# A change to a kernel

A Trainium2 kernel in Tile. Each change is traced through the code before it is run; then its result is given, and at the end why.

## The inputs

From the reference program:

~~~python
D_MODEL = 1024
BATCH = 1
SEQ = 256
DEPTH = 2
DEC_BATCH = 1
DEC_SEQ = 1024
PAST_LEN = 512
GRID_W = 64
N_REC = (DEPTH + 1) // 2
N_ATT = DEPTH // 2
POOL_WIDTH = D_MODEL // 2
POOL_WINDOWS = (2, 4, 8, 16)
POOL_GROUPS = len(POOL_WINDOWS)
POOL_GROUP_DIM = POOL_WIDTH // POOL_GROUPS
REC_WIDTH = D_MODEL // 2
REC_HEAD_DIM = 128
REC_HEADS = REC_WIDTH // REC_HEAD_DIM
CHUNK = 16
REC_IN_WIDTH = 2 * POOL_WIDTH + 5 * REC_WIDTH
REC_OUT_IN = POOL_WIDTH + REC_WIDTH
ATT_HEAD_DIM = 128
ATT_HEADS = D_MODEL // ATT_HEAD_DIM
ATT_KV_HEADS = 2
ATT_WIDTH = ATT_HEADS * ATT_HEAD_DIM
KV_WIDTH = ATT_KV_HEADS * ATT_HEAD_DIM
ATT_IN_WIDTH = 2 * ATT_WIDTH + 2 * KV_WIDTH
AXIS_DIM = ATT_HEAD_DIM // 2
Q_BLOCK = 128
ROPE_THETA = 10000.0
EPS = 1e-6
F_MIN = 1e-6
kernel_name = "hybrid_pool_hgrn2_gqa_prefix_diffusion_step"
_drawn_inputs = setup_inputs
def setup_inputs(seed: int = 0) -> dict:
    key = jax.random.key(seed)
    ks = jax.random.split(key, 21)
    f32 = jnp.float32
    def nrm(k, shape, scale):
        return jax.random.normal(k, shape, f32) * scale
    D = D_MODEL
    return {
        "x_prompt": nrm(ks[0], (BATCH, SEQ, D), 1.0),
        "x_sample": nrm(ks[1], (DEC_BATCH, DEC_SEQ, D), 1.0),
        "c": nrm(ks[2], (DEC_BATCH, D), 1.0),
        "state_hgrn": nrm(ks[3], (DEC_BATCH, N_REC, 2, REC_HEADS, REC_HEAD_DIM, REC_HEAD_DIM), 0.5),
        "cache_k": nrm(ks[4], (DEC_BATCH, N_ATT, PAST_LEN, ATT_KV_HEADS, ATT_HEAD_DIM), 1.0),
        "cache_v": nrm(ks[5], (DEC_BATCH, N_ATT, PAST_LEN, ATT_KV_HEADS, ATT_HEAD_DIM), 1.0),
        "c_ctx": nrm(ks[6], (D,), 1.0),
        "ada_w": nrm(ks[7], (DEPTH, D, 3 * D), 0.5 * D ** -0.5),
        "ada_b": nrm(ks[8], (DEPTH, 3 * D), 0.02),
        "norm_pre": 1.0 + nrm(ks[9], (DEPTH, D), 0.05),
        "norm_post": 1.0 + nrm(ks[10], (DEPTH, D), 0.05),
        "rec_w_in": nrm(ks[11], (N_REC, D, REC_IN_WIDTH), D ** -0.5),
        "rec_lb_logits": nrm(ks[12], (N_REC, 2, REC_WIDTH), 0.1),
        "rec_head_norm": 1.0 + nrm(ks[13], (N_REC, REC_HEAD_DIM), 0.05),
        "pool_w": nrm(ks[14], (N_REC, POOL_GROUPS, POOL_GROUP_DIM, POOL_GROUP_DIM), POOL_GROUP_DIM ** -0.5),
        "pool_scale": 1.0 + nrm(ks[15], (N_REC, POOL_WIDTH), 0.05),
        "rec_w_out": nrm(ks[16], (N_REC, REC_OUT_IN, D), REC_OUT_IN ** -0.5),
        "att_w_in": nrm(ks[17], (N_ATT, D, ATT_IN_WIDTH), D ** -0.5),
        "att_q_norm": 1.0 + nrm(ks[18], (N_ATT, ATT_HEAD_DIM), 0.05),
        "att_k_norm": 1.0 + nrm(ks[19], (N_ATT, ATT_HEAD_DIM), 0.05),
        "att_w_out": nrm(ks[20], (N_ATT, ATT_WIDTH, D), ATT_WIDTH ** -0.5),
    }
def setup_inputs(seed=0):
    import zlib
    import numpy as np
    out = dict(_drawn_inputs(seed))
    spreads = {}
    factors = {'state_hgrn': 8.0,
     'norm_post': 2.858,
     'rec_head_norm': 4.735,
     'pool_scale': 5.469,
     'att_q_norm': 8.0}
    for name, (base, spread) in spreads.items():
        noise = np.random.default_rng([zlib.crc32(name.encode()), seed]).standard_normal(out[name].shape)
        drawn = base * np.exp(spread * noise) if base else spread * noise
        out[name] = __import__('jax').numpy.asarray(drawn.astype(out[name].dtype))
    for name, factor in factors.items():
        out[name] = (out[name] * factor).astype(out[name].dtype)
    return out
~~~

## The kernel

This version passes the check below. Parts that the changes do not touch are left out, as marked.

~~~python
from contextlib import ExitStack
import concourse.bass as bass
import concourse.tile as tile
from concourse import mybir
from concourse._compat import with_exitstack
F32 = mybir.dt.float32
F32R = mybir.dt.float32r
I32 = mybir.dt.int32
U8 = mybir.dt.uint8
AF = mybir.ActivationFunctionType
ALU = mybir.AluOpType
AX = mybir.AxisListType
PSUM = bass.MemoryType.PSUM
DRAM = bass.MemoryType.DRAM
P = 128
D = 1024
KC = D // P
LAT = 1024
CTX = 256
TILES = ((0, 512), (512, 512), (1024, 256))
EPS = 1e-6
F_MIN = 1e-6
WINDOWS = (2, 4, 8, 16)
HEADS = 4
LEVELS = (1, 2, 4, 8, 16, 32, 64)
QHEADS = 8
HD = 128
PAST = 512
SCALE = HD ** -0.5
WPRI = 3000
CAT_US = 2.0
CAT_D = 6.0
RES_US = 2.0
MID_PB = 5
MID_P0 = 5
MID_A2 = 10
MID_PRI = 300
FPRI2 = 2000
POST_US = 3.2
FIN_ORDER = (((0,), range(8)), ((1, 2), range(3)), ((1,), range(3, 8)), ((2,), range(3, 8)))
WXB = 10
FPRI = 300
KD_US = 5.0
ROPE_US = 14.0
LEV_US = 7.0
MOD_US = 6.0
RSQRT_SEED = float(0x5F3759DF)
# ... lines 48 to 54 left out
):
    nc = tc.nc
    V, A, G, T = nc.vector, nc.scalar, nc.gpsimd, nc.tensor
    dma = nc.sync.dma_start
    cp = ctx.enter_context(tc.tile_pool(name="cp", bufs=1))
    dp = ctx.enter_context(tc.tile_pool(name="dp", bufs=1, space=DRAM))
    def const(name, src, shape):
        t = cp.tile(shape, F32, tag=name, name=name)
        dma(t, src)
        return t
# ... lines 65 to 70 left out
    def later(name, src, shape):
        t = cp.tile(shape, F32, tag=name, name=name)
        late_consts.append((t, src))
        return t
    post = later("post", npost, [P, 2, KC])
    hn = later("hn", hnorm, [P, 1])
    ps_t = later("ps_t", pool_s, [P, 4])
    inv_d = cp.tile([P, 1], F32, tag="inv_d", name="inv_d")
    V.memset(inv_d, 1.0 / D)
    one_c = cp.tile([P, 1], F32, tag="one_c", name="one_c")
    V.memset(one_c, 1.0)
    inv_h = cp.tile([P, 1], F32, tag="inv_h", name="inv_h")
    V.memset(inv_h, 1.0 / P)
    sil_c = cp.tile([P, KC, 2], F32, tag="sil_c", name="sil_c")
    A.activation(sil_c, c_raw, AF.Sigmoid)
    V.tensor_tensor(sil_c, sil_c, c_raw, op=ALU.mult)
    lo_b = cp.tile([P, 8], F32, tag="lo_b", name="lo_b")
    one_lo = cp.tile([P, 8], F32, tag="one_lo", name="one_lo")
    def lower_bounds():
        e = cp.tile([P, 8], F32, tag="lb_e", name="lb_e")
        r = cp.tile([P, 8], F32, tag="lb_r", name="lb_r")
        V.tensor_tensor(e, lbt, lbt, op=ALU.subtract)
        A.activation(e, e, AF.Exp)
        V.reciprocal(r, e)
        V.tensor_tensor(e, e, r, op=ALU.mult)
        V.tensor_tensor(lo_b, e, e, op=ALU.subtract)
        V.tensor_scalar(lo_b, lo_b, 0.0, 1.0, op0=ALU.max, op1=ALU.min)
        V.tensor_scalar(one_lo, lo_b, -1.0, 1.0, op0=ALU.mult, op1=ALU.add)
    mod = [cp.tile([P, 24, 2], F32, tag=f"mod{l}", name=f"mod{l}") for l in range(2)]
    a_pre = [cp.tile([P, KC, 2], F32, tag=f"apre{l}", name=f"apre{l}") for l in range(2)]
    g_post = [cp.tile([P, KC, 2], F32, tag=f"gpost{l}", name=f"gpost{l}") for l in range(2)]
    cat_d = [
        [[dp.tile([P, n], F32, tag=f"cat{l}_{k}_{i}", name=f"cat{l}_{k}_{i}") for i, (_, n) in enumerate(TILES)]
         for k in range(KC)] for l in range(2)
    ]
    x1_d = [[dp.tile([P, n], F32, tag=f"x1_{k}_{i}", name=f"x1_{k}_{i}") for i, (_, n) in enumerate(TILES)] for k in range(KC)]
    g_d = [[dp.tile([P, n], F32, tag=f"g_{k}_{i}", name=f"g_{k}_{i}") for i, (_, n) in enumerate(TILES)] for k in range(KC)]
    q_d = [[dp.tile([P, n], F32, tag=f"q_{k}_{i}", name=f"q_{k}_{i}") for i, (_, n) in enumerate(TILES)] for k in range(KC)]
    small = ctx.enter_context(tc.tile_pool(name="small", bufs=3))
    def rsqrt_cols(src, n, scale):
        v = small.tile([P, 16], F32, tag="rs_v", name="rs_v")[:, :n]
        V.tensor_scalar(v, src, scale, EPS, op0=ALU.mult, op1=ALU.add)
        i = small.tile([P, 16], I32, tag="rs_i", name="rs_i")[:, :n]
        t = small.tile([P, 16], F32, tag="rs_t", name="rs_t")[:, :n]
        y = small.tile([P, 16], F32, tag="rs_y", name="rs_y", bufs=4)[:, :n]
        V.tensor_scalar(i, v.bitcast(I32), 1, None, op0=ALU.logical_shift_right)
# ... lines 117 to 122 left out
    def channel_rstd(sq, n, inv, ps_sm, ps_bc, bc_tag):
        nch = n // P
        pc = ps_sm.tile([P, 16], F32, tag="sm", name="pc")[:, :nch]
        for c in range(nch):
            T.matmul(pc[:, c : c + 1], sq[:, c * P : (c + 1) * P], inv, start=True, stop=True)
        y = rsqrt_cols(pc, nch, 1.0)
        return row_bcast(y, nch, ps_bc, bc_tag)
    def row_bcast(cols, nch, ps_bc, bc_tag):
        pb = ps_bc.tile([P, 512], F32, tag=bc_tag, name="pb")
        for c in range(nch):
            T.matmul(pb[:, c * P : (c + 1) * P], cols[:, c : c + 1].to_broadcast([P, P]), ident, start=True, stop=True)
        return pb
    def mod_bias(l, jb, pm):
        V.tensor_tensor(
            mod[l][:, 4 * jb : 4 * jb + 4, :], pm,
            adab[:, l, 4 * jb : 4 * jb + 4].unsqueeze(2).to_broadcast([P, 4, 2]), op=ALU.add)
    def ada_tile(l, jb, k, pool, tag, bufs):
        raw = pool.tile([P, 512], F32, tag=tag, name="ada_raw", bufs=bufs)
        dma(raw, ada[l, k * P : (k + 1) * P, jb * 512 : (jb + 1) * 512])
        return raw
    def mod_block_pe(l, jb, raws, pool, ps_big, big_tag, ps_sm):
        pr = ps_big.tile([P, 512], F32, tag=big_tag, name="mod_row")[:2]
        for k in range(KC):
            T.matmul(pr, sil_c[:, k, :], raws(k), start=(k == 0), stop=(k == KC - 1))
        row = pool.tile([2, 512], F32, tag="mrow", name="mrow")
        A.copy(row, pr)
        pm = ps_sm.tile([P, 16], F32, tag="sm", name="pm")[:, :8].rearrange("p (j s) -> p j s", s=2)
        for j in range(4):
            T.matmul(pm[:, j, :], row[:, j * P : (j + 1) * P], ident[:2, :2], start=True, stop=True)
        mod_bias(l, jb, pm)
    def mod_block_dve(l, jb, raws, acc_tile, ps_sm):
        acc = [acc_tile(s) for s in range(2)]
        for k in range(KC):
            raw = raws(k)
            for s in range(2):
                if k == 0:
                    V.tensor_scalar(acc[s], raw, sil_c[:, k, s : s + 1], None, op0=ALU.mult)
                else:
                    V.scalar_tensor_tensor(acc[s], raw, sil_c[:, k, s : s + 1], acc[s], op0=ALU.mult, op1=ALU.add)
        mod_cols(l, jb, acc, ps_sm)
    def mod_block_act(l, jb, raws, acc_tile, tmp_tile, ps_sm):
        acc = [acc_tile(s) for s in range(2)]
        for k in range(KC):
            raw = raws(k)
            for s in range(2):
                dst = acc[s] if k == 0 else tmp_tile()
                A.activation(dst, raw, AF.Copy, scale=sil_c[:, k, s : s + 1])
                if k:
                    G.tensor_tensor(acc[s], acc[s], dst, op=ALU.add)
        mod_cols(l, jb, acc, ps_sm)
    def mod_cols(l, jb, acc, ps_sm):
        pm = ps_sm.tile([P, 16], F32, tag="sm", name="pm")[:, :8].rearrange("p (j s) -> p j s", s=2)
        for j in range(4):
            for s in range(2):
                T.matmul(pm[:, j, s : s + 1], acc[s][:, j * P : (j + 1) * P], one_c, start=True, stop=True)
        mod_bias(l, jb, pm)
    def mod_pre(l, kb):
        k = slice(4 * kb, 4 * kb + 4)
        V.scalar_tensor_tensor(
            a_pre[l][:, k, :], mod[l][:, KC + 4 * kb : KC + 4 * kb + 4, :], 1.0,
            pre[:, l, k].unsqueeze(2).to_broadcast([P, 4, 2]), op0=ALU.add, op1=ALU.mult)
    def mod_post(l):
        V.tensor_tensor(
            g_post[l], mod[l][:, 2 * KC :, :], post[:, l, :].unsqueeze(2).to_broadcast([P, KC, 2]), op=ALU.mult)
    def seq_of(i):
        return 0 if i < 2 else 1
    def prenorm_stats(l, i, xs, tp, ps_sm, ps_bc, bc_tag):
        n = TILES[i][1]
        acc = tp.tile([P, 512], F32, tag="acc", name="acc")[:, :n]
        for k in range(KC):
            if k == 0:
                A.activation(acc, xs[k], AF.Square)
            else:
                sq = tp.tile([P, 512], F32, tag="sq", name="sq")[:, :n]
                A.activation(sq, xs[k], AF.Square)
                G.tensor_tensor(acc, acc, sq, op=ALU.add)
        return channel_rstd(acc, n, inv_d, ps_sm, ps_bc, bc_tag)
    def prenorm_apply(l, i, xs, pb, hh, hl, tp, ks=range(KC)):
        n = TILES[i][1]
        s = seq_of(i)
        for k in ks:
            t = tp.tile([P, 512], F32, tag="ht", name="ht")[:, :n]
            V.scalar_tensor_tensor(t, xs[k], a_pre[l][:, k, s : s + 1], pb[:, :n], op0=ALU.mult, op1=ALU.mult)
            A.activation(hh[k], t, AF.Identity, bias=mod[l][:, k, s : s + 1])
            V.scalar_tensor_tensor(hl[k], t, mod[l][:, k, s : s + 1], hh[k].bitcast(F32), op0=ALU.add, op1=ALU.subtract)
    def alloc_h(pool, l, lazy=False):
        def high_slot(i, k, dtype=F32R):
            return pool.tile([P, TILES[i][1]], dtype, tag=f"hh{i}_{k}", name=f"hh{l}_{i}_{k}")
        hh = [[None if lazy else high_slot(i, k) for k in range(KC)] for i in range(len(TILES))]
        hl = [[None] * KC for _ in TILES]
        def low_slot(i, k, dtype):
            return pool.tile([P, TILES[i][1]], dtype, tag=f"hl{i}_{k}", name=f"hl{l}_{i}_{k}")
        return hh, hl, low_slot, high_slot
    wp = ctx.enter_context(tc.tile_pool(name="wp", bufs=1))
    def raw_w(src, name="w_raw"):
        raw = wp.tile([P, 512], F32, tag="wr", name=name, bufs=3)
        dma(raw, src)
        return raw
    def w_pair():
        return [wp.tile([P, 512], F32R, tag="wx", name=n, bufs=WXB) for n in ("w_hi", "w_lo")]
    def split_w(raw, act_hi=False, lo_eng=None, slots=w_pair):
        hi, lo = slots()
        if act_hi:
            A.copy(hi, raw)
        else:
            G.tensor_scalar(hi, raw, 1.0, 0.0, op0=ALU.mult, op1=ALU.add)
        (lo_eng or G).tensor_tensor(lo, raw, hi.bitcast(F32), op=ALU.subtract)
        return hi, lo
    hp0_cm = tc.tile_pool(name="hp0", bufs=1)
    hp0 = hp0_cm.__enter__()
    hh, hl, low0, _ = alloc_h(hp0, 0)
    class Issue:
        def __init__(self):
            self.clock = 0.0
            self.tasks = []
            self.fills = []
        def spend(self, us):
            self.clock += us
        def spawn(self, prio, gen, delay=0.0):
            self.tasks.append([self.clock + delay, prio, gen])
        def run(self):
            while self.tasks or self.fills:
# ... lines 245 to 267 left out
    def mm(out, lhsT, rhs, start, stop):
        T.matmul(out, lhsT, rhs, start=start, stop=stop)
        n = 1
        for x in out.shape[1:]:
            n *= x
        iss.spend(max(n, 256) / 2370.0 if lhsT.dtype == F32R else max(n, 128) / 600.0)
    def transpose(out, src):
        T.transpose(out, src, ident)
        iss.spend(0.11)
    def load_w(src, pri=WPRI, **kw):
        wh, wl = [], []
        for half in range(2):
            with tc.high_priority(offset=pri):
                raw = raw_w(src[:, half * 512 : (half + 1) * 512])
                hi, lo = split_w(raw, **kw)
            wh += [hi[:, k * P : (k + 1) * P] for k in range(4)]
            wl += [lo[:, k * P : (k + 1) * P] for k in range(4)]
        return wh, wl
    def proj_fill(pool, name, i, w, rh, rl, done):
        n = TILES[i][1]
        ps = pool.tile([P, 512], F32, tag="pj", name=name)[:, :n]
        for k in range(KC):
            mm(ps, w[0][k], rh[k], k == 0, False)
            mm(ps, w[0][k], rl[k], False, False)
            mm(ps, w[1][k], rh[k], False, k == KC - 1)
            if k < KC - 1:
                yield 0
        done(ps)
        yield 0
    def chunk_fills(chunks, load, first=None):
        w = first[0] if first else load(chunks[0][0])
        for j, (src, cond, tiles) in enumerate(chunks):
            while not cond():
                yield "blocked"
            nxt = load(chunks[j + 1][0]) if j + 1 < len(chunks) else None
            for make in tiles:
                yield from make(w)
            w = nxt
    iss = Issue()
    ch, cl = [[[None] * KC for _ in TILES] for _ in range(2)]
    def cat_split(i, k, raw, lo_eng):
        n = TILES[i][1]
        ch[i][k] = hp0.tile([P, n], F32R, tag=f"hh{i}_{k}", name=f"ch{i}_{k}")
        cl[i][k] = hp0.tile([P, n], F32R, tag=f"hl{i}_{k}", name=f"cl{i}_{k}")
        A.copy(ch[i][k], raw)
        lo_eng.tensor_tensor(cl[i][k], raw, ch[i][k].bitcast(F32), op=ALU.subtract)
    cat_raw, w_mid = [], []
    def phase_a(es):
        ent = es.enter_context
        rp = ent(tc.tile_pool(name="ra", bufs=1, reuse_waits="tile"))
        pj = ent(tc.tile_pool(name="a_pj", bufs=3, space=PSUM, reuse_waits="tile"))
        lv = ent(tc.tile_pool(name="a_lv", bufs=2, space=PSUM, reuse_waits="tile"))
        ms = ent(tc.tile_pool(name="a_ms", bufs=2, space=PSUM, reuse_waits="tile"))
        sm = ent(tc.tile_pool(name="a_sm", bufs=1, space=PSUM, reuse_waits="tile"))
        pw_t = rp.tile([P, 4, P], F32, tag="pw", name="pw_t")
        edge = rp.tile([P, 4, 16], F32, tag="edge", name="edge")
        masks = rp.tile([P, 7, P], U8, tag="masks", name="masks")
        ORDER = (1, 0, 2)
        seen = set()
        def has(*keys):
            return lambda: all(k in seen for k in keys)
        def r1(tag, i):
            return rp.tile([P, TILES[i][1]], F32, tag=f"{tag}_{i}", name=f"{tag}_{i}")
        def r2(tag, i):
            return rp.tile([P, 2, TILES[i][1]], F32, tag=f"{tag}_{i}", name=f"{tag}_{i}")
        def silu_evac(ps, out):
            A.activation(out, ps, AF.Sigmoid)
            V.tensor_tensor(out, ps, out, op=ALU.mult)
        def halves(ap, h):
            v = ap.rearrange("p (b two h) -> p b two h", two=2, h=h)
            return v[:, :, 0, :], v[:, :, 1, :]
        def cut(t, off, ln, lev):
            x = t[:, 0, off : off + ln]
            gap = t.ap[1][0]
            return bass.AP(x.tensor, x.offset, [list(x.ap[0]), [2 * lev, ln // (2 * lev)], [lev + gap, 2], [1, lev]])
        Q, F, VT, GT, GP, U, GOT = {}, {}, {}, {}, {}, {}, {}
        def levels(h, i):
# ... lines 345 to 358 left out
            pl = lv.tile([P, 512], F32, tag="lv", name="lv_d")[:, :n]
# ... lines 360 to 364 left out
            def kcopy(lev):
                kc = r1("KC", i)
                A.copy(kc.rearrange("p (b two h) -> p b two h", two=2, h=lev), cut(k2, 0, n, lev))
                return kc
            kc = kcopy(1)
            yield 1.0
            for li, lev in enumerate(LEVELS):
                pl = lv.tile([P, 512], F32, tag="lv", name=f"lv_{lev}")[:, :n]
# ... lines 373 to 394 left out
                else:
                    t2 = small.tile([P, 2, 4], F32, tag="tot", name="tot", bufs=6)[:, :, :nb]
# ... lines 397 to 407 left out
        def vtrans(h, i):
            n = TILES[i][1]
            yield 1.0
            vt = VT[i]
            pt = ms.tile([P, 512], F32, tag="ms", name="vtp")[:, :n]
            for c in range(n // P):
                transpose(pt[:, c * P : (c + 1) * P], vt[:, c * P : (c + 1) * P])
            A.copy(vt, pt)
            seen.add(("v", h, i))
        def s_tile(tag):
            return rp.tile([P, P], F32, tag=tag, name=tag, bufs=6 if tag == "SF" else 9)
        def step(s_prev, a_col, u, tag):
            s_new = s_tile(tag)
            with tc.high_priority(offset=FPRI):
                if s_prev is None:
                    V.tensor_copy(s_new, u)
                else:
                    V.scalar_tensor_tensor(s_new, s_prev, a_col, u, op0=ALU.mult, op1=ALU.add)
            return s_new
        def out(h, i, sf, sb):
# ... lines 428 to 434 left out
            po = ms.tile([P, 512], F32, tag="ms", name="po")[:, :n]
# ... lines 436 to 444 left out
            sq = rp.tile([P, 512], F32, tag="sq", name="sq", bufs=2)[:, :n]
# ... lines 446 to 450 left out
            pc = sm.tile([P, 16], F32, tag="sm", name="pc")[:, :nch]
# ... lines 452 to 457 left out
            pb = ms.tile([P, 512], F32, tag="ms", name="pb")[:, :n]
# ... lines 459 to 464 left out
        def finish(h):
# ... lines 466 to 473 left out
            def update(i, d):
# ... lines 475 to 477 left out
                pt = ms.tile([P, 512], F32, tag="ms", name="kt_p")[:, :n]
# ... lines 479 to 481 left out
                kt = rp.tile([P, 512], F32, tag="kt", name="kt", bufs=2)[:, :n]
# ... lines 483 to 485 left out
                pu = ms.tile([P, 512], F32, tag="ms", name="u_p")[:, :n]
# ... lines 487 to 490 left out
            def chunk(u, c):
                return u[:, c * P : (c + 1) * P]
            def back(i, u):
                for c in range(3, -1, -1):
                    cc = 4 * i + c
                    if cc > 0:
                        sb[cc - 1] = step(sb[cc], GOT[h, i][3][:, 1, c : c + 1], chunk(u, c), "SB")
            def fwd(i, u):
                for c in range(4):
                    cc = 4 * i + c
                    if cc < 7:
                        sf[cc + 1] = step(sf[cc], GOT[h, i][3][:, 0, c : c + 1], chunk(u, c), "SF")
# ... lines 503 to 505 left out
            uf1 = rp.tile([P, 512], F32, tag="UF", name="UF")
# ... lines 507 to 528 left out
        LOFF = 8
        COFF = LAT + 24
        UW = LAT + CTX + 32
        pos = (LOFF, LOFF + 512, COFF)
        def pool_tail(g):
# ... lines 534 to 537 left out
            for i in (0, 1, 2):
# ... lines 539 to 541 left out
                while st_ < w:
                    span -= st_
                    b = rp.tile([P, 528], F32, tag=f"pb{tog}", name=f"pb{tog}")[:, :span]
# ... lines 545 to 551 left out
                d = rp.tile([P, 528], F32, tag=f"pb{tog}", name="pd")[:, :n]
# ... lines 553 to 558 left out
                pp = ms.tile([P, 512], F32, tag="ms", name="pp")[:, :n]
# ... lines 560 to 566 left out
        MENG = V
        AENG = {mybir.EngineType.PE}
        def modulations():
            for l, jb in ((0, 4), (0, 5), (1, 2), (1, 0), (1, 3), (1, 1), (1, 4), (1, 5)):
                acc = [rp.tile([P, 512], F32, tag=f"macc{s}", name=f"macc{s}") for s in range(2)]
# ... lines 572 to 580 left out
                pm = sm.tile([P, 16], F32, tag="sm", name="pm")[:, :8].rearrange("p (j s) -> p j s", s=2)
# ... lines 582 to 590 left out
        def pf(oc, i, done):
            return lambda w: proj_fill(pj, f"pj_{oc}_{i}", i, w, hh[i], hl[i], done)
        def c_q(h, tiles=ORDER):
            def done(i, ps):
                Q[i] = r1("Q", i)
                silu_evac(ps, Q[i])
            cond = has(*[("got", h - 1, i) for i in range(3)]) if h else has(*[("h", i) for i in tiles])
            return w0[8 + h], cond, [pf(8 + h, i, lambda ps, i=i: done(i, ps)) for i in tiles]
        def c_f(h, d, tiles=ORDER):
            col = d * 4 + h
            def done(i, ps):
                if d == 0:
                    F[i] = r2("F", i)
                f = F[i][:, d, :]
                A.activation(f, ps, AF.Sigmoid)
                A.activation(f, f, AF.Identity, bias=lo_b[:, col : col + 1], scale=one_lo[:, col : col + 1])
                G.tensor_scalar(f, f, F_MIN, 1.0, op0=ALU.max, op1=ALU.min)
                seen.add(("f", h, d, i))
            cond = has(*[("got", h - 1, i) for i in range(3)]) if h else has(*[("h", i) for i in tiles])
            return w0[12 + col], cond, [pf(12 + col, i, lambda ps, i=i: done(i, ps)) for i in tiles]
        def c_v(h, tiles=ORDER):
            def done(i, ps):
                VT[i] = r1("V", i)
                A.copy(VT[i], ps)
                iss.spawn(2, vtrans(h, i))
            cond = has(*[("out", h - 1, i) for i in range(3)]) if h else has(*[("h", i) for i in tiles])
            return w0[20 + h], cond, [pf(20 + h, i, lambda ps, i=i: done(i, ps)) for i in tiles]
        def c_g(h):
            def done(i, ps):
                GT[i] = r1("G", i)
                silu_evac(ps, GT[i])
                seen.add(("g", h, i))
            cond = has(*[("g_used", h - 1, i) for i in range(3)]) if h else has()
            return w0[24 + h], cond, [pf(24 + h, i, lambda ps, i=i: done(i, ps)) for i in (0, 1, 2)]
        GROUPS = (3, 2, 1, 0)
        def c_u(g):
            def done(i, ps):
                if i == 0:
                    U[0] = rp.tile([P, UW], F32, tag="pu", name="pu")
                    for lo, hi in ((0, 8), (LOFF + LAT, COFF), (COFF + CTX, UW)):
                        G.memset(U[0][:, lo:hi], 0.0)
                A.copy(U[0][:, pos[i] : pos[i] + TILES[i][1]], ps)
                seen.add(("u", g, i))
            cond = has(("u_used", g + 1)) if g < 3 else has()
            return w0[g], cond, [pf(g, i, lambda ps, i=i: done(i, ps)) for i in (0, 1, 2)]
        def c_gp(g):
            def done(i, ps):
# ... lines 638 to 640 left out
                if g == 0 and i == 0:
                    raws = [t[:, j, :] for t in [r2(tag, 0) for tag in ("K2", "Q2", "F")] for j in range(2)]
                    raws += [r1(tag, 0) for tag in ("A", "V")]
                    for k in range(1, KC):
                        dma(raws[k], cat_d[0][k][0])
                        cat_split(0, k, raws[k], G)
                    cat_raw.append(raws[0])
                if g == 0 and i == 1:
                    w_mid.append(load_w(w0o[0], act_hi=True))
            cond = has(*[("gp_used", g + 1, i) for i in range(3)]) if g < 3 else has()
            return w0[4 + g], cond, [pf(4 + g, i, lambda ps, i=i: done(i, ps)) for i in (0, 1, 2)]
        SLOT_TAGS = (("K2", 0), ("Q2", 0), ("F", 0), ("K2", 1)), (("Q2", 1), ("A", 0), ("A", 1), ("V", 0), ("V", 1), ("G", 0), ("G", 1))
        def ada_load(jb, half):
            raws = []
            for tag, i in SLOT_TAGS[half]:
                if tag in ("K2", "Q2", "F"):
                    t = r2(tag, i)
                    raws += [t[:, 0, :], t[:, 1, :]]
                else:
                    raws.append(r1(tag, i))
            for k in range(KC):
                dma(raws[k], ada[0, k * P : (k + 1) * P, jb * 512 : (jb + 1) * 512])
            return raws
        X = {}
        def x_of(i, k):
            return X[i, k]
        def x_load(i):
            o, n = TILES[i]
            for k in range(KC):
                X[i, k] = low0(i, k, F32)
                dma(X[i, k], xT[:, k, o : o + n])
        def x_squares(i, acc, eng):
            n = TILES[i][1]
            for k in range(KC):
                if k == 0:
                    A.activation(acc, x_of(i, k), AF.Square)
                else:
                    sq = rp.tile([P, 512], F32, tag="sq", name="sq", bufs=2)[:, :n]
                    A.activation(sq, x_of(i, k), AF.Square)
                    eng.tensor_tensor(acc, acc, sq, op=ALU.add)
        def x_cols(i, acc):
            nch = TILES[i][1] // P
            pc = sm.tile([P, 16], F32, tag="sm", name="pc")[:, :nch]
            for c in range(nch):
                mm(pc[:, c : c + 1], acc[:, c * P : (c + 1) * P], inv_d, True, True)
            return rsqrt_cols(pc, nch, 1.0)
        def x_rows(i, y):
            n = TILES[i][1]
            pb = ms.tile([P, 512], F32, tag="ms", name="pb")[:, :n]
            for c in range(n // P):
                mm(pb[:, c * P : (c + 1) * P], y[:, c : c + 1].to_broadcast([P, P]), ident, True, True)
            return pb
        def x_apply(i, pb, ks):
            n = TILES[i][1]
            s = seq_of(i)
            def low(k, t):
                hl[i][k] = low0(i, k, F32R)
                V.scalar_tensor_tensor(
                    hl[i][k], t, mod[0][:, k, s : s + 1], hh[i][k].bitcast(F32), op0=ALU.add, op1=ALU.subtract)
            held = None
            for k in ks:
                t = rp.tile([P, 512], F32, tag="kt", name="ht", bufs=2)[:, :n]
                V.scalar_tensor_tensor(t, x_of(i, k), a_pre[0][:, k, s : s + 1], pb, op0=ALU.mult, op1=ALU.mult)
                A.activation(hh[i][k], t, AF.Identity, bias=mod[0][:, k, s : s + 1])
                if held:
                    low(*held)
                held = (k, t)
            low(*held)
        def mod_rows(jb, raws, pause, ks=range(KC), sums=None):
            pr = lv.tile([P, 512], F32, tag="lv", name="mod_row")[:2]
# ... lines 711 to 716 left out
            pm = sm.tile([P, 16], F32, tag="sm", name="pm")[:, :8].rearrange("p (j s) -> p j s", s=2)
# ... lines 718 to 726 left out
        def mod_sums(raws, acc, ks):
            for k in ks:
                for s in range(2):
                    if k == ks[0]:
                        V.tensor_scalar(acc[s], raws[k], sil_c[:, k, s : s + 1], None, op0=ALU.mult)
                    else:
                        V.scalar_tensor_tensor(
                            acc[s], raws[k], sil_c[:, k, s : s + 1], acc[s], op0=ALU.mult, op1=ALU.add)
        def small_loads():
            dma(pw_t, pool_w)
            dma(edge, edge_d)
            for t, src in late_consts:
                dma(t, src)
            for li in range(7):
                mf = rp.tile([P, 512], F32, tag="GP_1", name="mf")[:, :P]
                dma(mf, masks_d[:, li, :])
                G.tensor_scalar(masks[:, li, :], mf, 1.0, 0.0, op0=ALU.mult, op1=ALU.add)
        parts = []
        def load_more():
            for src, cond, tiles in (c_q(0, (1,)), c_f(0, 0, (1,))):
                parts.append((tiles[0], load_w(src, pri=0)))
        def opening():
            r2_ = ada_load(2, 0)
            x_load(1)
            r0_ = ada_load(0, 1)
            acc = rp.tile([P, 512], F32, tag="macc0", name="xacc")
# ... lines 753 to 759 left out
            yield from mod_rows(0, r0_, 0.0)
            pb = x_rows(1, y)
            r1_ = ada_load(1, 1)
            x_load(0)
            x_load(2)
            x_apply(1, pb, range(4))
            yield from mod_rows(3, r3_, 0.0)
            mod_pre(0, 1)
            seen.add("h1a")
            sums = [rp.tile([P, 528], F32, tag=f"pb{s}", name=f"msum{s}")[:, :512] for s in range(2)]
            mod_sums(r1_, sums, range(4, 8))
            acc0 = rp.tile([P, 512], F32, tag="macc1", name="xacc")
            x_squares(0, acc0, V)
            acc2 = rp.tile([P, 512], F32, tag="UF", name="xacc")[:, :CTX]
# ... lines 774 to 776 left out
            yield from mod_rows(1, r1_, 0.0, range(4), sums)
            x_apply(1, pb, range(4, 8))
            yield 2.0
            seen.add(("h", 1))
# ... lines 781 to 788 left out
        def opening_fill():
# ... lines 790 to 792 left out
            for j in range(3):
                if j == 2:
                    src, cond, tiles = c_f(0, 1, (1,))
                    gens.append(tiles[0](load_w(src, pri=0)))
                for _ in range(4):
                    next(gens[j])
# ... lines 799 to 801 left out
            for j in range(3):
                yield from gens[j]
                if j == 0:
                    first.append(load_w(c_v(0)[0]))
        rest = (0, 2)
        chunks = [c_v(0, (1,)), c_q(0, rest), c_f(0, 0, rest), c_f(0, 1, rest), c_v(0, rest)]
# ... lines 808 to 817 left out
        iss.spawn(9, modulations(), 70.0)
        iss.fills.append(opening_fill())
        iss.fills.append(chunk_fills(chunks, load_w, first))
        iss.run()
    AENG = {mybir.EngineType.PE, mybir.EngineType.DVE}
    with ExitStack() as es, tc.manual_schedule(engines=AENG):
        phase_a(es)
    hp_cm = tc.tile_pool(name="hp1", bufs=1, side="right", reuse_waits="tile")
    hp = hp_cm.__enter__()
    hh1, hl1, low1, high1 = alloc_h(hp, 1, lazy=True)
    MIDENG = {mybir.EngineType.PE, mybir.EngineType.DVE}
    def mid_phase(es):
        ent = es.enter_context
        rp = ent(tc.tile_pool(name="rm", bufs=1, reuse_waits="tile"))
        pj = ent(tc.tile_pool(name="m_pj", bufs=4, space=PSUM, reuse_waits="tile"))
        bc = ent(tc.tile_pool(name="m_bc", bufs=2, space=PSUM, reuse_waits="tile"))
        sm = ent(tc.tile_pool(name="m_sm", bufs=1, space=PSUM, reuse_waits="tile"))
        seen = set()
        def has(*keys):
            return lambda: all(k in seen for k in keys)
        def ring(tag, n, bufs):
            return rp.tile([P, 512], F32, tag=tag, name=tag, bufs=bufs)[:, :n]
        acc = {}
        def load_cat(i):
            for k in range(KC):
                raw = high1(i, k, F32)
                dma(raw, cat_d[0][k][i])
                cat_split(i, k, raw, V)
                yield CAT_US
        Y = {}
        def y_of(i, k):
            return Y[i, k]
        def out_done(o, i, ps):
# ... lines 851 to 853 left out
            if o == 0:
                acc[i] = ring("acc", n, 3)
                A.activation(acc[i], ps, AF.Square)
            else:
                sq = ring("sq", n, 2)
                A.activation(sq, ps, AF.Square)
                V.tensor_tensor(acc[i], acc[i], sq, op=ALU.add)
            if o == KC - 1:
                iss.spawn(1 + i, post_chain(i))
        def stats(src, n):
            nch = n // P
            pc = sm.tile([P, 16], F32, tag="sm", name="pc")[:, :nch]
            for c in range(nch):
                mm(pc[:, c : c + 1], src[:, c * P : (c + 1) * P], inv_d, True, True)
            with tc.high_priority(offset=MID_PRI):
                y = rsqrt_cols(pc, nch, 1.0)
            yield MID_PB
            pb = bc.tile([P, 512], F32, tag="bc", name="pb")[:, :n]
            for c in range(nch):
                mm(pb[:, c * P : (c + 1) * P], y[:, c : c + 1].to_broadcast([P, P]), ident, True, True)
            return pb
        def post_chain(i):
            o_, n = TILES[i]
            s = seq_of(i)
            yield MID_P0
            pb = yield from stats(acc[i], n)
            a2 = ring("acc", n, 3)
            for k in range(KC):
                y = y_of(i, k)
                xr = high1(i, k, F32)
                dma(xr, xT[:, k, o_ : o_ + n])
                V.scalar_tensor_tensor(y, y, g_post[0][:, k, s : s + 1], pb, op0=ALU.mult, op1=ALU.mult)
                V.tensor_tensor(y, y, xr, op=ALU.add)
                dma(x1_d[k][i], y)
                if k % 2:
                    yield RES_US
                if k == 0:
                    A.activation(a2, y, AF.Square)
                else:
                    sq = ring("sq", n, 2)
                    A.activation(sq, y, AF.Square)
                    V.tensor_tensor(a2, a2, sq, op=ALU.add)
            yield MID_A2 + n / 32.0
            pb = yield from stats(a2, n)
            for k in range(KC):
                y = y_of(i, k)
                t = ring("ht", n, 2)
                V.scalar_tensor_tensor(t, y, a_pre[1][:, k, s : s + 1], pb, op0=ALU.mult, op1=ALU.mult)
                hh1[i][k] = high1(i, k)
                A.activation(hh1[i][k], t, AF.Identity, bias=mod[1][:, k, s : s + 1])
                hl1[i][k] = low1(i, k, F32R)
                V.scalar_tensor_tensor(
                    hl1[i][k], t, mod[1][:, k, s : s + 1], hh1[i][k].bitcast(F32), op0=ALU.add, op1=ALU.subtract)
                if k % 2:
                    yield RES_US
            yield 2.0
            seen.add(("h", i))
        def g_done(o, i, ps):
            n = TILES[i][1]
            sg = ring("sg", n, 2)
            A.activation(sg, ps, AF.Sigmoid)
            V.tensor_tensor(sg, ps, sg, op=ALU.mult)
            dma(g_d[o][i], sg)
        def po(o, i):
            return lambda w: proj_fill(pj, f"po_{i}_{o}", i, w, ch[i], cl[i], lambda ps: out_done(o, i, ps))
        def pg(o, i):
            return lambda w: proj_fill(pj, f"pg_{i}_{o}", i, w, hh1[i], hl1[i], lambda ps: g_done(o, i, ps))
        iss.spawn(9, (x for i in (2, 1) for x in load_cat(i)), CAT_D)
        chunks = []
        for tiles in ((0,), (2, 1)):
            chunks += [(w0o[o], has(), [po(o, i) for i in tiles]) for o in range(KC)]
        for tiles in ((0,), (2, 1)):
            cond = has(*[("h", i) for i in tiles])
            chunks += [(w1g[o], cond, [pg(o, i) for i in tiles]) for o in range(KC)]
        iss.fills.append(chunk_fills(chunks, lambda src: load_w(src, act_hi=True), w_mid))
        iss.run()
    with ExitStack() as es, tc.manual_schedule(engines=MIDENG):
        mid_phase(es)
    hp0_cm.__exit__(None, None, None)
    kvp = tc.tile_pool(name="kv", bufs=1, reuse_waits="tile")
    kv = kvp.__enter__()
    NKC = (PAST + LAT) // P
    slot = lambda tag, n: kv.tile([P, n], F32R, tag=tag, name=tag)
# ... lines 937 to 944 left out
    VSPLIT = 7
    VLEFT = 1
    BENG = {mybir.EngineType.PE}
    vwork = [(i, c) for i in range(3) for c in range(TILES[i][1] // P)]
    def load_block(col):
        whs, wls = [], []
        for kk in range(KC // 2):
            with tc.high_priority(offset=WPRI):
                raw = raw_w(w1q[col, :, kk * 512 : (kk + 1) * 512])
                hi, lo = split_w(raw, act_hi=True, lo_eng=V if kk % 2 else G)
            whs += [hi[:, :256], hi[:, 256:]]
            wls += [lo[:, :256], lo[:, 256:]]
        return whs, wls
    def tok_steps(ps, i, c, w):
        s = slice(c * P, (c + 1) * P)
        for k in range(KC):
            mm(ps, hh1[i][k][:, s], w[0][k], k == 0, False)
            mm(ps, hh1[i][k][:, s], w[1][k], False, False)
            mm(ps, hl1[i][k][:, s], w[0][k], False, k == KC - 1)
            yield 0
    def v_store(i, c, ps, raw):
        vc = NKC + c if i == 2 else PAST // P + 4 * i + c
        if i == 2:
            A.copy(raw, ps)
            dma(nv[c * P : (c + 1) * P, :], raw)
        A.copy(vh[vc], ps)
        V.tensor_tensor(vl[vc], ps, vh[vc].bitcast(F32), op=ALU.subtract)
    def phase_b(es):
        ent = es.enter_context
        rp = ent(tc.tile_pool(name="rb", bufs=2, reuse_waits="tile"))
        pj = ent(tc.tile_pool(name="b_pj", bufs=5, space=PSUM, reuse_waits="tile"))
        tr = ent(tc.tile_pool(name="b_tr", bufs=3, space=PSUM, reuse_waits="tile"))
        seen = set()
        def has(*keys):
            return lambda: all(k in seen for k in keys)
        rc = rp.tile([P, 8, HD], F32, tag="rc", name="rc", bufs=1)
        dma(rc, rope_c)
        rs = rp.tile([P, 8, HD], F32, tag="rs", name="rs", bufs=1)
        dma(rs, rope_s)
        qn_t = rp.tile([P, HD], F32, tag="qn", name="qn_t", bufs=1)
        dma(qn_t, qn.to_broadcast([P, HD]))
        V.tensor_scalar(qn_t, qn_t, SCALE, None, op0=ALU.mult)
        kn_t = rp.tile([P, HD], F32, tag="kn", name="kn_t", bufs=1)
        dma(kn_t, kn.to_broadcast([P, HD]))
        def t256(tag, bufs=2):
            return rp.tile([P, 256], F32, tag=tag, name=tag, bufs=bufs)
# ... lines 991 to 1004 left out
        def heads_t(z):
            pt = tr.tile([P, 512], F32, tag="tr", name="tr")
            for j in range(2):
                s = slice(j * P, (j + 1) * P)
                transpose(pt[:, s], z[:, s])
            return pt
        def k_store(z, dst_h, dst_l, off):
            pt = heads_t(z)
            for j in range(2):
                s = slice(j * P, (j + 1) * P)
                d = slice(off, off + P)
                A.copy(dst_h[j][:, d], pt[:, s])
                V.tensor_tensor(dst_l[j][:, d], pt[:, s], dst_h[j][:, d].bitcast(F32), op=ALU.subtract)
        def cache():
            for c in range(PAST // P):
                kraw = t256("kraw", 1)
                dma(kraw, ck[:, c, :])
                vraw = t256("vraw", 1)
                dma(vraw, cv[:, c, :])
                G.tensor_scalar(vh[c], vraw, 1.0, 0.0, op0=ALU.mult, op1=ALU.add)
                G.tensor_tensor(vl[c], vraw, vh[c].bitcast(F32), op=ALU.subtract)
                yield 6.0
                k_store(kraw, kth, ktl, c * P)
        def normed(b, i, zs, ss):
# ... lines 1029 to 1031 left out
            if b < 4:
                qe = [rp.tile([P, 512], F32, tag=f"qe{j}", name=f"qe{j}")[:, : nch * P] for j in range(2)]
            ready = []
            for c in range(nch):
# ... lines 1036 to 1040 left out
                if b == 4 and i == 2:
                    dma(nk[c * P : (c + 1) * P, :], z)
                ready.append(rope(z, 4 * i + c) if i < 2 else z)
            yield ROPE_US
            for c in range(nch):
# ... lines 1046 to 1059 left out
        def block(b):
            def make(i):
                def gen(w):
                    nch = TILES[i][1] // P
                    zs = []
                    ss = small.tile([P, 8], F32, tag="ss", name="ss")[:, : 2 * nch]
                    for c in range(nch):
                        ps = pj.tile([P, 512], F32, tag="pj", name=f"tok_{b}_{i}_{c}")[:, :256]
# ... lines 1068 to 1072 left out
                        V.tensor_reduce(
                            ss[:, 2 * c : 2 * c + 2], sq.rearrange("p (h d) -> p h d", d=HD), axis=AX.X, op=ALU.add)
                        zs.append(z)
                        yield 0
                    iss.spawn(b, normed(b, i, zs, ss))
                return gen
            return b, has(), [make(i) for i in range(3)]
        def vgen(i, c):
            def gen(w):
                ps = pj.tile([P, 512], F32, tag="pj", name=f"v_{i}_{c}")[:, :256]
                yield from tok_steps(ps, i, c, w)
                v_store(i, c, ps, None)
                vw.append(w)
            return gen
        vw = []
        iss.spawn(9, cache(), 10.0)
        chunks = [block(b) for b in range(5)] + [(5, has(), [vgen(i, c) for i, c in vwork[:VSPLIT]])]
        iss.fills.append(chunk_fills(chunks, load_block))
        iss.run()
        return vw[0]
# ... lines 1093 to 1095 left out
    def phase_c(es):
        ent = es.enter_context
        rp = ent(tc.tile_pool(name="rc", bufs=2, reuse_waits="tile"))
        ss = ent(tc.tile_pool(name="c_s", bufs=4, space=PSUM, reuse_waits="tile"))
        pt_p = ent(tc.tile_pool(name="c_pt", bufs=2, space=PSUM, reuse_waits="tile"))
        po_p = ent(tc.tile_pool(name="c_po", bufs=2, space=PSUM, reuse_waits="tile"))
        def head_setup(i, h):
# ... lines 1103 to 1110 left out
            q = wp.tile([P, 512], F32, tag="wr", name="q", bufs=3)[:, :n]
            dma(q, q_d[h][i])
            g = rp.tile([P, 512], F32, tag="g", name="g", bufs=3)[:, :n]
            dma(g, g_d[h][i])
            qh = rp.tile([P, 512], F32R, tag="qh", name="qh")[:, :n]
            ql = rp.tile([P, 512], F32R, tag="ql", name="ql")[:, :n]
            G.tensor_scalar(qh, q, 1.0, 0.0, op0=ALU.mult, op1=ALU.add)
            G.tensor_tensor(ql, q, qh.bitcast(F32), op=ALU.subtract)
            sums = small.tile([P, 4, 3], F32, tag="sums", name="sums")
            return dict(i=i, h=h, n=n, kvh=kvh, groups=groups, kh=kh, kl=kl, vb=vb, g=g, qh=qh, ql=ql, sums=sums)
        def units(hd):
            if len(hd["groups"]) > 1:
                return [[(qc, gi, ko, kn_, 0) for gi, (ko, kn_) in enumerate(hd["groups"])]
                        for qc in range(hd["n"] // P)]
            return [[(qc, 0, 0, CTX, qc) for qc in range(hd["n"] // P)]]
        def unit_setup(hd, parts):
            rows = parts[-1][4] + 1
            u = dict(hd=hd, parts=parts, rows=rows, sps=[])
            u["mx"] = small.tile([P, 4], F32, tag="mx", name="mx")
            u["p"] = rp.tile([P, 1536], F32, tag="p", name="p", bufs=2)
            return u
        def score_part(u, x):
# ... lines 1133 to 1136 left out
            ps = ss.tile([P, 512], F32, tag="s", name="s_ps")[:, :kn_]
# ... lines 1138 to 1142 left out
            else:
                V.tensor_reduce(u["mx"][:, x : x + 1], ps, axis=AX.X, op=ALU.max)
            u["sps"].append(ps)
        def expo_bias(u):
            u["nm"] = u["mx"]
            if u["rows"] == 1:
                u["nm"] = small.tile([P, 1], F32, tag="nm", name="nm")
                V.tensor_reduce(u["nm"], u["mx"][:, : len(u["parts"])], axis=AX.X, op=ALU.max, negate=True)
        def expo_part(u, x):
            qc, gi, ko, kn_, row = u["parts"][x]
            o = x * 512 if u["rows"] == 1 else x * CTX
            A.activation(u["p"][:, o : o + kn_], u["sps"][x], AF.Exp, bias=u["nm"][:, row : row + 1],
                         accum_out=u["hd"]["sums"][:, qc, gi : gi + 1])
        def transpose_part(u, x):
            hd = u["hd"]
            if "pth" not in hd:
                if not late:
                    hp_cm.__exit__(None, None, None)
                    rt_cm = tc.tile_pool(name="rt", bufs=2, side="right", reuse_waits="tile")
                    late.append(fin_stack.enter_context(rt_cm))
                for t in ("pth", "ptl"):
                    if hd["i"] < 2:
                        hd[t] = [late[0].tile([P, 4, 512], F32R, tag=f"{t}{gi}", name=f"{t}{gi}")
                                 for gi in range(len(hd["groups"]))]
                    else:
                        pc = wp.tile([P, 512], F32R, tag="wx", name=t, bufs=WXB)
# ... lines 1169 to 1173 left out
            pt = pt_p.tile([P, 512], F32, tag="pt", name="pt")
# ... lines 1175 to 1180 left out
            if gi == 2:
                pc = wp.tile([P, 512], F32, tag="wr", name="pc", bufs=3)
# ... lines 1183 to 1189 left out
        def low_part(u):
            if u["lo"] is not None:
                u["lo"]()
                u["lo"] = None
        def totals(hd):
            n = hd["n"]
            nq = n // P
            if len(hd["groups"]) > 1:
                tot = small.tile([P, 4], F32, tag="stot", name="stot")[:, :nq]
# ... lines 1199 to 1201 left out
            rcol = small.tile([P, 4], F32, tag="rcol", name="rcol")[:, :nq]
            V.reciprocal(rcol, tot)
            rd = dp.tile([n], F32, tag=f"rd{hd['h']}_{hd['i']}", name=f"rd{hd['h']}_{hd['i']}")
            dma(rd.rearrange("(c p) -> p c", p=P), rcol)
            rb = wp.tile([P, 512], F32, tag="wr", name="rb", bufs=3)[:, :n]
            dma(rb, rd.unsqueeze(0).to_broadcast([P, n]))
            G.tensor_tensor(hd["g"], hd["g"], rb, op=ALU.mult)
        def values(hd):
# ... lines 1210 to 1212 left out
            def part(j, q):
                if j == 0 and q == 0:
                    hd["po"] = po_p.tile([P, 512], F32, tag="po", name="po")[:, :n]
# ... lines 1216 to 1233 left out
        def v_items(i, c):
            def steps():
                ps = po_p.tile([P, 512], F32, tag="po", name=f"v_{i}_{c}")[:, :256]
                yield from tok_steps(ps, i, c, vw)
                raw = wp.tile([P, 512], F32, tag="wr", name="vraw", bufs=3)[:, :256] if i == 2 else None
                v_store(i, c, ps, raw)
            g = steps()
            return [lambda: next(g)] * KC + [lambda: next(g, None)]
# ... lines 1242 to 1245 left out
        for j in range(len(work) + 1):
# ... lines 1247 to 1258 left out
            e = [lambda x=x: expo_part(cur, x) for x in range(ns)]
            low = [lambda: low_part(prev)] if prev else []
            take = -(-len(fill) // max(left, 1))
            pv, fill = fill[:take], fill[take:]
            left -= 1
            half = (len(pv) + 1) // 2
            seq = t[:1] + s[:1] + low + s[1:] + ([lambda: expo_bias(cur)] if cur else [])
            seq += t[1:2] + low + e[:1] + pv[:half] + t[2:] + e[1:] + pv[half:]
            for op in seq:
# ... lines 1268 to 1280 left out
    def cat_load(i, raw, hi, lo, k):
        dma(raw, cat_d[1][k][i])
        A.copy(hi, raw)
        V.tensor_tensor(lo, raw, hi.bitcast(F32), op=ALU.subtract)
        fh[i].append(hi)
        fl[i].append(lo)
    def wide(i):
        quad = lambda tag, dt: late[0].tile([P, 4, 512], dt, tag=tag, name=f"{tag}_{i}")
        raws = [quad("pth0", F32), quad("ptl0", F32)]
        his = [quad("pth1", F32R), quad("ptl1", F32R)]
        los = [quad("pth2", F32R), quad("ptl2", F32R)]
        fh[i], fl[i] = [], []
        for k in range(KC):
            cat_load(i, *[x[k // 4][:, k % 4, :] for x in (raws, his, los)], k)
    def first():
        wide(0)
        w_first.append(load_w(w1o[0], act_hi=True))
# ... lines 1298 to 1300 left out
    def fin_phase(es):
        ent = es.enter_context
        rp = ent(tc.tile_pool(name="rf", bufs=1, reuse_waits="tile"))
        pj = ent(tc.tile_pool(name="f_pj", bufs=4, space=PSUM, reuse_waits="tile"))
        bc = ent(tc.tile_pool(name="f_bc", bufs=2, space=PSUM, reuse_waits="tile"))
        sm = ent(tc.tile_pool(name="f_sm", bufs=1, space=PSUM, reuse_waits="tile"))
        def ring(tag, n, bufs):
            return rp.tile([P, 512], F32, tag=tag, name=tag, bufs=bufs)[:, :n]
# ... lines 1309 to 1311 left out
        for k in range(KC):
            n = TILES[2][1]
            raw = rp.tile([P, n], F32, tag="craw", name="craw", bufs=3)
            hi, lo = [rp.tile([P, n], F32R, tag=f"{t}2_{k}", name=f"{t}2_{k}") for t in ("ch", "cl")]
            cat_load(2, raw, hi, lo, k)
        quads = {i: [late[0].tile([P, 4, 512], F32, tag=t, name=f"y_{i}") for t in ("pth0", "ptl0")] for i in range(2)}
        y2, xr2 = [[rp.tile([P, 2, TILES[2][1]], F32, tag=f"{t}{o}", name=f"{t}{o}") for o in range(KC // 2)]
# ... lines 1319 to 1321 left out
        def post_chain(i):
# ... lines 1323 to 1326 left out
            pc = sm.tile([P, 16], F32, tag="sm", name="pc")[:, :nch]
# ... lines 1328 to 1332 left out
            pb = bc.tile([P, 512], F32, tag="bc", name="pb")[:, :n]
# ... lines 1334 to 1364 left out
        def loader(key):
            return w_first.pop() if w_first else load_w(w1o[key[0]], act_hi=True)
        def po(o, i):
            return lambda w: proj_fill(pj, f"po_{i}_{o}", i, w, fh[i], fl[i], lambda ps: done(o, i, ps))
# ... lines 1369 to 1374 left out
_INS = ["xT", "cT", "ada", "ada_b", "npre", "npost", "w0", "lb", "hnorm", "pool_w", "pool_s", "w0o",
        "w1q", "w1g", "w1o", "qn", "kn", "ck", "cv", "st", "ident", "masks", "rope_c", "rope_s", "edge"]
_OUTS = [("yT", (P, KC, LAT + CTX)), ("nst", (2, HEADS, P, P)), ("nk", (CTX, 256)), ("nv", (CTX, 256))]
# ... lines 1378 to 1383 left out
        same = (idx[:, None] // (2 * h)) == (idx[None, :] // (2 * h))
# ... lines 1385 to 1434 left out
def kernel(**inputs):
# ... lines 1436 to 1441 left out
    for name in _INS:
        a = data[name]
        arrays[f"in_{name}"] = a
        args.append(nc.dram_tensor(f"in_{name}", a.shape, mybir.dt.from_np(a.dtype), kind="ExternalInput").ap())
    for name, shape in _OUTS:
        args.append(nc.dram_tensor(f"out_{name}", shape, F32, kind="ExternalOutput").ap())
# ... lines 1448 to 1458 left out
~~~

## The check

Each version is built for the chip and then run in the instruction-level simulator with its race detector on. The run must end, and the outputs must be finite and agree with the reference within bounds. A version can fail by a data race, a semaphore race, a deadlock, NaN or inf, wrong values, a read of memory that it has not written, or a refusal by the build. The simulator fills memory that was never written with NaN and refuses most reads of bytes that still belong to an earlier tile. Tile gives a tile its slot at its first write; tiles of one tag take their slots in the order in which the code first writes them, while other ready work may be reordered; a deadlock over slots is found when the kernel is built.

## Change 1, to the kernel above

~~~diff
--- before.py
+++ after.py
@@ -30,10 +30,10 @@
 WPRI = 3000
 CAT_US = 2.0
 CAT_D = 6.0
-RES_US = 2.0
+RES_US = 1.5
 MID_PB = 5
 MID_P0 = 5
-MID_A2 = 10
+MID_A2 = 4
 MID_PRI = 300
 FPRI2 = 2000
 POST_US = 3.2
@@ -893,19 +893,24 @@
                     sq = ring("sq", n, 2)
                     A.activation(sq, y, AF.Square)
                     V.tensor_tensor(a2, a2, sq, op=ALU.add)
-            yield MID_A2 + n / 32.0
+            yield MID_A2
             pb = yield from stats(a2, n)
-            for k in range(KC):
-                y = y_of(i, k)
-                t = ring("ht", n, 2)
-                V.scalar_tensor_tensor(t, y, a_pre[1][:, k, s : s + 1], pb, op0=ALU.mult, op1=ALU.mult)
-                hh1[i][k] = high1(i, k)
-                A.activation(hh1[i][k], t, AF.Identity, bias=mod[1][:, k, s : s + 1])
+            def low(k, t):
                 hl1[i][k] = low1(i, k, F32R)
                 V.scalar_tensor_tensor(
                     hl1[i][k], t, mod[1][:, k, s : s + 1], hh1[i][k].bitcast(F32), op0=ALU.add, op1=ALU.subtract)
-                if k % 2:
-                    yield RES_US
+            for k in range(0, KC, 2):
+                held = []
+                for x in (k, k + 1):
+                    t = ring("ht", n, 2)
+                    V.scalar_tensor_tensor(
+                        t, y_of(i, x), a_pre[1][:, x, s : s + 1], pb, op0=ALU.mult, op1=ALU.mult)
+                    hh1[i][x] = high1(i, x)
+                    A.activation(hh1[i][x], t, AF.Identity, bias=mod[1][:, x, s : s + 1])
+                    held.append((x, t))
+                for x, t in held:
+                    low(x, t)
+                yield RES_US
             yield 2.0
             seen.add(("h", i))
         def g_done(o, i, ps):
~~~

### Trace

1. The diff, hunk by hunk.
 - Constants: `RES_US` 2.0 to 1.5 and `MID_A2` 10 to 4. Both are delays in the issue clock of `mid_phase`. They move where a chain resumes among the fills, so they alter program order on PE and DVE.
 - `yield MID_A2 + n / 32.0` becomes `yield MID_A2`. For n = 512 the wait goes from 26 to 4; for n = 256 from 18 to 4. It touches where the second `stats` (tags `sm`, `bc`, `rs_*`) is placed.
 - The second loop of `post_chain` becomes pairs. It touches ring `ht` (bufs 2), `high1(i, x)` (tag `hh{i}_{x}`), `low1(i, k, F32R)` (tag `hl{i}_{k}`), the lists `hh1` and `hl1`, and a new closure `low`.

2. Order model. `tc.manual_schedule(engines=MIDENG)` names PE and DVE, so these two are taken to keep the code's order. ACT, DMA and GpSimd work may be reordered when ready. A slot deadlock therefore needs a tile whose first write stands in the code before an access of the tile it must replace. The rings are examined for that.

3. Ring `ht`, bufs 2. Trip k = 0: x = 0 writes t0 on DVE, ACT reads it for hh1[i][0]; x = 1 writes t1, ACT reads it for hh1[i][1]; then `low(0, t0)` and `low(1, t1)`. Trip k = 2: t2 needs t0's slot, and t0's readers are ACT(0) and low(0), both earlier in the code. Middle trip k = 4 and last trip k = 6 repeat this with (4, 5) and (6, 7). Can another chain take a third `ht` while two are held? The only `yield` in the trip is `yield RES_US` after `for x, t in held: low(x, t)`, so at a switch nothing is pending in code order. Two slots suffice exactly.

4. Does t1's write wait on something behind it? On the first trip of a second chain, t0 and t1 reuse slots of the other chain's last pair, whose ACT and `low` reads are already in the code. DVE order is t0, t1, low0, low1. low0 waits for ACT(0), which waits for t0 and the release of the hh slot. No edge points forward.

5. Indices and closure. `range(0, KC, 2)` with x in (k, k + 1) covers 0 to 7 once each. `low(k, t)` has its own k; i, s come from this generator's frame, and each call of `post_chain(i)` has its own. `mod[1][:, k, s : s + 1]` and `a_pre[1][:, x, s : s + 1]` keep the old operands, so the arithmetic is the same: t = y·a_pre·pb, hh = round(t + bias), hl = (t + bias) − hh.

6. Slots `hh{i}_{x}`. Who holds the slot before hh1? `xr = high1(i, k, F32)`, read by `V.tensor_tensor(y, y, xr, op=ALU.add)` in the first loop, which ends before the second `stats`. For i = 1 and 2, `load_cat` used the same tag earlier still, read by `cat_split`; `proj_fill` needs ch[i][k] before chain i can even be spawned. The hh1 write comes after all of them.

7. Slots `hl{i}_{k}`. Where `Y[i, k]` lives is in left-out lines of `out_done`. Suppose it is the same tag as low1: would `low(x)` overwrite y too early? y(x) is read by the second-loop multiply before low(x) in every pair, by ACT Square and `dma(x1_d[k][i], y)` in the first loop. The slot's release waits on all accessors, and every one precedes low(x) in the code. If y lives elsewhere, the question does not arise. The regrouping moves y reads for x + 1 ahead of low(x), which cannot harm in either case.

8. Shorter delay before the second `stats`. Is a2 complete? The last write of a2 is `V.tensor_tensor(a2, a2, sq, op=ALU.add)` at k = 7, after the last `if k % 2: yield RES_US` and before `yield MID_A2`. The matmul `mm(pc[:, c : c + 1], src[...], inv_d, True, True)` reads a2 and gets a tracked dependency. The old delay only gave ACT and DVE time. Now PE may stall on it, but a2's producers on DVE stand before anything PE has yet to feed, and the Squares need only y, already issued. The stall ends.

9. Ring `acc`, bufs 3. Each chain holds acc[i] until the first `stats` is in the code, then a2 alone. Three chains, one live tile each, gives three at most under any interleaving. The fourth first write (a2 of chain 0 or acc[1], whichever is last) finds acc[0] already read by the column matmuls: a2_0 is asked for only after them, and acc[2] and acc[1] are each the only tile of their chain.

10. Ring `bc`, bufs 2, is the tight place: pb is held across yields. Could three chains hold one each? Chain 0 is spawned after eight tile-0 projections. Its clock is 5, 5, 4 × 1.5, 4, 5, 4 × 1.5, 2, about 33 plus small matmul cost and delays of resumption (the run loop is left out). Formerly it was about 59. Chains 2 and 1 are spawned after o = 7 of the second group: per o, 24 × 256/2370 = 2.6 plus 24 × 512/2370 = 5.2, so near 60 for eight, and pb of chain 2 comes 10 later. The change moves chain 0's end farther away from them. Chains 2 and 1 hold one pb each, and the first pb of a chain has all its readers in the code before the second is made. Two banks serve them.

11. PSUM and small rings. `sm` has one bank; pc is read by `rsqrt_cols` right behind the matmuls with no yield between, so a second pc never precedes the read. `rs_y` has 4 slots and at most three chains keep one y over `yield MID_PB`. PSUM banks: 4 + 2 + 1 = 7 of 8, unchanged. In pb, each column matmul is start and stop in its own columns, so cleared bits on the shared bank do no harm; the Trainium skill (PSUM page) says the first matmul of a group clears bits, not data.

12. Consumers. `seen.add(("h", i))` follows the last `low` and `yield 2.0`; `pg` chunks test `has(*[("h", i) for i in tiles])`, so hh1[i][k] and hl1[i][k] are filled before `rh[k]` and `rl[k]` are taken. Earlier readiness only shortens "blocked". `MID_A2` and `RES_US` show no other use in the printed lines.

13. Same-engine hazards. Between t0's write and low0 there is now one DVE instruction, t1. The Trainium skill (VectorE page) warns that DVE program order alone does not make a read-after-write safe. Here low0 also reads `hh1[i][x].bitcast(F32)`, which ACT writes after reading t0, so the wait on ACT covers t0's completion, and semaphores are generated from the tracked accesses. Operands are full 128-partition SBUF tiles, with pb as the only PSUM input of its instruction, which is legal.

14. Weighing. No fault was met. The riskiest new access is the write of t(k+2) into the slot of t(k) while a pair is held; it is closed by `for x, t in held: low(x, t)` standing before `yield RES_US`. The remaining doubt is in the hidden run loop and its effect on `bc` with three chains, where the new delays lower the overlap. The forecast is that the version passes.

Verdict before the run: it passes the check (chance of passing: 93 in 100).

### Result

The version passed the check.

## Why change 1 passed

A near version deadlocked:

~~~text
DeadlockException: Deadlock detected!
Tile ht_7825 (needed by I-7826, InstTensorScalarPtr from kernel.py::905) is waiting for a slot of tag 'ht' (without tag= or offset=, a tile's tag is its name) of pool 'rm' (bufs=2); all of that tag's slots are held by ht_7791, ht_7821.
Tile sg_7983 (needed by I-7984, InstActivation from kernel.py::919) is waiting for a slot of tag 'sg' (without tag= or offset=, a tile's tag is its name) of pool 'rm' (bufs=2); all of that tag's slots are held by sg_7875, sg_7942.
[cut]
~~~

From that version to this one:

~~~diff
--- before.py
+++ after.py
@@ -900,16 +900,16 @@
                 V.scalar_tensor_tensor(
                     hl1[i][k], t, mod[1][:, k, s : s + 1], hh1[i][k].bitcast(F32), op0=ALU.add, op1=ALU.subtract)
-            held = []
-            for k in range(KC):
-                t = ring("ht", n, 2)
-                V.scalar_tensor_tensor(t, y_of(i, k), a_pre[1][:, k, s : s + 1], pb, op0=ALU.mult, op1=ALU.mult)
-                hh1[i][k] = high1(i, k)
-                A.activation(hh1[i][k], t, AF.Identity, bias=mod[1][:, k, s : s + 1])
-                if held:
-                    low(*held)
-                held = (k, t)
-                if k % 2:
-                    yield RES_US
-            low(*held)
+            for k in range(0, KC, 2):
+                held = []
+                for x in (k, k + 1):
+                    t = ring("ht", n, 2)
+                    V.scalar_tensor_tensor(
+                        t, y_of(i, x), a_pre[1][:, x, s : s + 1], pb, op0=ALU.mult, op1=ALU.mult)
+                    hh1[i][x] = high1(i, x)
+                    A.activation(hh1[i][x], t, AF.Identity, bias=mod[1][:, x, s : s + 1])
+                    held.append((x, t))
+                for x, t in held:
+                    low(x, t)
+                yield RES_US
             yield 2.0
             seen.add(("h", i))
~~~

The risky place is ring `ht` with bufs=2, because DVE keeps the code's order and `low` is the last reader of each `t`. Three `post_chain` generators share the ring and can switch at every `yield`. In the passing version both tiles of a pair are read by `for x, t in held:` / `low(x, t)` before `yield RES_US`. No chain leaves an unread `ht` behind when it pauses, so the next chain finds two slots whose readers already stand in the code.

The near version ran `if held: low(*held)` one trip late. At its `yield RES_US`, after an odd k, `held` still carried one tile whose `low` was not yet written in the code. Another chain could then take the second slot for its k = 0. Its k = 1 multiply needed a third slot, while `low` for k = 0 stood behind that multiply.

The message shows this: `ht_7825` waits while `ht_7791` and `ht_7821` hold both slots. Likely `ht_7791` is the tile that another chain carried over its yield, and `ht_7821` is the waiting chain's own tile for k = 0. The `sg` wait is likely a consequence on blocked DVE order. The rule comes from the code and the message: a slot is freed only by its accessors, and where these and the waiting write are on one engine that keeps the code's order, they must precede the waiting write.

The trace in hindsight. The forecast was right. Step 3 decided it: it asked whether another chain could take a third `ht` while two are held, and closed that with the only `yield` of the trip coming after both `low` calls. That is what the near version lacked. The recounts hold: chain 0 sums to 33 against 59 before, eight output blocks come to about 62 against "near 60", and PSUM uses 7 of 8 banks. Step 2 rests on a reading of `manual_schedule`, step 7 on where `Y[i, k]` lives, and step 10 on the hidden `run` loop. The pass settles the `bc` doubt for this schedule. It settles nothing about the chip.

To carry over. When a loop in interleaved generators delays the last read of a ring tile, count the tiles still unread at each `yield` and add those the next chain takes before its own first release. The sum must fit the ring's `bufs` where one engine that keeps code order does both the first writes and the last reads.
